# A change to a kernel

A Trainium2 kernel in raw Bass. Each change is traced through the code before it is run; then its result is given, and at the end why.

## The inputs

From the reference program:

~~~python
D_MODEL = 1024
BATCH = 1
SEQ = 256
DEPTH = 2
DEC_BATCH = 8
DEC_SEQ = 1
PAST_LEN = 2048
PAGE_SIZE = 128
N_MIX = 4
N_HEADS = 4
HEAD_DIM = 64
MIX_WIDTH = N_HEADS * HEAD_DIM
RWKV_W_RANK = 64
RWKV_A_RANK = 64
RWKV_G_RANK = 128
RWKV_COLS = 3 * MIX_WIDTH + RWKV_W_RANK + RWKV_A_RANK + RWKV_G_RANK
HGRN_COLS = 4 * MIX_WIDTH
RET_COLS = 4 * MIX_WIDTH
MLSTM_QK = 2 * MIX_WIDTH
MLSTM_COLS = 4 * MIX_WIDTH + 2 * N_HEADS
GATE_COLS = N_MIX * D_MODEL
IN_COLS = RWKV_COLS + HGRN_COLS + RET_COLS + MLSTM_COLS + GATE_COLS
MLSTM_CONV = 4
CHUNK = 64
RET_THETA = 10000.0
PEER_HEADS = 8
PEER_N_KEYS = 128
PEER_N_EXPERTS = PEER_N_KEYS * PEER_N_KEYS
PEER_TOPK = 16
PEER_QDIM = 128
PEER_QHALF = PEER_QDIM // 2
PEER_BLOCK = 256
NORM_EPS = 1e-6
RWKV_GN_EPS = 64e-5
HEAD_NORM_EPS = 1e-5
MASK_NEG = -1e30
LB_FLOOR = 1e-30
kernel_name = 'hybrid_rwkv7_hgrn2_retnet_mlstm_peer_step'
~~~

The reference program's inputs, by name, type and shape:

~~~text
x_prompt: float32 [1, 256, 1024]
x_sample: float32 [8, 1, 1024]
state_rwkv_shift: float32 [2, 8, 1024]
state_rwkv_S: float32 [2, 8, 4, 64, 64]
state_hgrn_S: float32 [2, 8, 4, 64, 64]
state_ret_S: float32 [2, 8, 4, 64, 64]
state_mlstm_conv: float32 [2, 8, 3, 512]
state_mlstm_C: float32 [2, 8, 4, 64, 64]
state_mlstm_n: float32 [2, 8, 4, 64]
state_mlstm_m: float32 [2, 8, 4]
ln1_g: float32 [2, 1024]
w_in: float32 [2, 1024, 8200]
rwkv_mu: float32 [2, 1024]
rwkv_w0: float32 [2, 256]
rwkv_w_up: float32 [2, 64, 256]
rwkv_a0: float32 [2, 256]
rwkv_a_up: float32 [2, 64, 256]
rwkv_g_up: float32 [2, 128, 256]
rwkv_k_k: float32 [2, 256]
rwkv_k_a: float32 [2, 256]
rwkv_r_k: float32 [2, 256]
rwkv_ln_g: float32 [2, 256]
rwkv_ln_b: float32 [2, 256]
hgrn_lb_logits: float32 [2, 256]
hgrn_norm_g: float32 [2, 256]
mlstm_conv_w: float32 [2, 4, 512]
mlstm_conv_b: float32 [2, 512]
mlstm_ig_b: float32 [2, 4]
mlstm_fg_b: float32 [2, 4]
mlstm_norm_g: float32 [2, 256]
w_branch: float32 [2, 4, 256, 1024]
w_out: float32 [2, 1024, 1024]
ln2_g: float32 [2, 1024]
peer_w_q: float32 [2, 1024, 1024]
peer_keys: float32 [2, 8, 2, 128, 64]
peer_u: float32 [2, 16384, 1024]
peer_v: float32 [2, 16384, 1024]
lnf_g: float32 [1024]
~~~

## The kernel

This version passes the check below. Parts that the changes do not touch are left out, as marked.

~~~python
from contextlib import ExitStack
import numpy as np
import concourse.bass as bass
from concourse import mybir
F32 = mybir.dt.float32
U32 = mybir.dt.uint32
ALU = mybir.AluOpType
ACT = mybir.ActivationFunctionType
AX_X = mybir.AxisListType.X
P = 128
D = 1024
KT = D // P
SEQ = 256
NS = 8
N = SEQ + NS
L = 2
# ... lines 17 to 19 left out
TT = SEQ // P
CH = 64
NCH = SEQ // CH
EXPERTS = 128 * 128
PH = 8
TOPK = 16
SLOTS = PH * TOPK
PAST = 2048
BLOCK = 2048
# ... lines 29 to 34 stand in the diff
GATES_AT = (3, 10, 2, 1)
VAR_BANKS = (0, 1, 4, 5, 6, 7, 0, 1)
BRANCH_BANKS = (0, 1, 4, 5)
BRANCH_SLOTS = (4, 0, 1, 2)
STRETCHES = (1, 3, 4, 5, 7, 8, 9, 11, 12, 13, 14, 16)
EXP_AT = (4, 13)
# ... lines 41 to 47 stand in the diff
PAR = dict(mu=(0, 8), w0=(8, 2), a0=(10, 2), kk=(12, 2), ka=(14, 2), rk=(16, 2), ln_g=(18, 2), ln_b=(20, 2),
           hg=(22, 2), mg=(24, 2), cw=(26, 16), cb=(42, 4), ln1=(46, 8), ln2=(54, 8), ig_b=(62, 1), fg_b=(63, 1))
NPAR = 64
NGLOB = 8 + 2 * L
V_F, V_K, V_Q, V_V, V_RW = 0, 3, 6, 9, 12
# ... lines 53 to 55 left out
def constants():
# ... lines 57 to 79 left out
    half = HD // 2
# ... lines 81 to 84 left out
    rot = np.zeros((P, P))
# ... lines 86 to 114 left out
    at, n = {}, 0
    for k, v in t.items():
        at[k] = (n, v.shape[1])
        n += v.shape[1]
    return np.concatenate([np.asarray(v, np.float32) for v in t.values()], 1).astype(np.float32), at, n
_, CONST_AT, NCONST = constants()
ARENA = 22352
def build(nc, A, O):
    with ExitStack() as ctx:
        def sb(name, shape, dt=F32):
            return ctx.enter_context(nc.sbuf_tensor(name, shape, dt))
        sems = {}
        def sem(name, per_layer=True):
            s = ctx.enter_context(nc.semaphore(name))
            if per_layer:
                sems[name] = s
            return s
        x = sb("x", [P, KT, N])
        const = sb("const", [P, NCONST])
# ... lines 134 to 144 left out
        m_old = sb("m_old", [4, NS])
        xn = sb("xn", [P, KT, N])
        ring = sb("ring", [P, 5, BLOCK])
# ... lines 148 to 156 left out
        ps = ctx.enter_context(nc.psum_tensor("ps", [P, 8, 512], F32))
        def C(name, n=None):
            a, w = CONST_AT[name]
            return const[:, a:a + (n or w)]
# ... lines 161 to 163 left out
        def carve(*shape, at=None, dt=F32):
            n = int(np.prod(shape))
            if at is None:
                at = top[0]
                top[0] += n
            assert at + n <= ARENA, (at, n)
            v = arena[:, at:at + n]
            if dt != F32:
                v = v.bitcast(dt)
            if len(shape) == 1:
                return v
            names = " ".join(f"d{i}" for i in range(len(shape)))
            return v.rearrange(f"p ({names}) -> p {names}", **{f"d{i}": s for i, s in enumerate(shape)})
# ... lines 177 to 186 left out
        loga, aa, kk, kn, kka, t1 = [carve(PR, N) for _ in range(6)]
# ... lines 188 to 195 left out
        xt = carve(8, P, at=RW * N + 8 * P)
        alt, kbt = carve(TT, 256), carve(TT, 256)
        vc = carve(NCH, 256)
        bv = carve(TT, 256, at=mix - 2 * PR * N)
# ... lines 200 to 212 left out
        rows = carve(10, N)
# ... lines 214 to 224 left out
        svt, svt2 = carve(PR, P), carve(PR, P)
# ... lines 226 to 229 left out
        po = carve(4, 2, HD)
        pn = carve(1)
        sa, sab = carve(HD), carve(HD)
        more_gates = carve(6, N)
        rs8 = carve(8, N, at=mix)
        fg8 = carve(8, N, at=mix + 8 * N)
        merged = carve(8, N, at=mix)
        used_up = [t for t in range(32) if t not in (HG + 6, HG + 7, RT + 6, RT + 7, ML + 6, ML + 7)]
        gates = [proj[:, t, :] for t in used_up] + [more_gates[:, t, :] for t in range(32 - len(used_up))]
        rstd = yy[:, 0, :]
        top[0] = 0
        xtok = carve(3, D)
        eidx = carve(TT, SLOTS)
        gate_w = carve(TT, SLOTS)
# ... lines 244 to 250 stand in the diff
        qpe = carve(PH, SEQ)
        qz = carve(PH, NS * PH)
        sc0 = carve(PH * 2, P)
        xrep = carve(KT, P)
# ... lines 255 to 261 stand in the diff
        v16 = carve(PH, 2, TOPK)
        i16 = carve(PH, 2, TOPK, dt=U32)
        i16f = carve(PH, 2, TOPK)
        t16 = carve(PH, TOPK)
        j16 = carve(PH, TOPK, dt=U32)
        ja, jb = carve(PH, TOPK, dt=U32), carve(PH, TOPK, dt=U32)
# ... lines 268 to 286 stand in the diff
        once = {name: sem(name, False) for name in ("sp_once", "pool_zero", "dve_lb", "act_lb")}
        def S(name):
            return once[name] if name in once else sems[name]
        w_full = [sem(f"w_full{j}", False) for j in range(5)]
        w_free = [sem(f"w_free{j}", False) for j in range(5)]
        bank_full = [sem(f"bank_full{j}", False) for j in range(8)]
        bank_free = [sem(f"bank_free{j}", False) for j in range(8)]
        value_full = [sem(f"value_full{j}", False) for j in range(VB)]
        out_done = sem("out_done")
# ... lines 296 to 307 stand in the diff
            steps = PE_STEPS if name.startswith("pe_") else ACT_STEPS
            return steps.index(name.split("_")[1]) + 1
        def take(e, s, n):
            e.wait_ge(s, n)
            e.sem_clear(s)
        class Own:
            def __init__(self, e, name):
                self.e, self.s, self.n = e, sem(name, False), 0
            def clear(self):
                self.e.sem_clear(self.s)
                self.n = 0
            def __call__(self, ins):
                ins.then_inc(self.s, 1)
                self.n += 1
                self.e.wait_ge(self.s, self.n)
# ... lines 323 to 330 stand in the diff
        def bc(ap, k, shape):
            return ap.unsqueeze(k).to_broadcast(shape)
        @block.sync
        def _(e):
            e.dma_start(x[:, :, :], A["x"]).then_inc(S("sp_once"), 16)
            e.dma_start(const[:, :], A["const"]).then_inc(S("sp_once"), 16)
            e.dma_start(glob[:, :], A["glob"]).then_inc(S("sp_once"), 16)
            with e.Fori(0, L) as l:
                def lay(name):
                    return A[name][bass.ds(l, 1)]
# ... lines 341 to 347 left out
                def block_of(j, n):
                    take(e, w_free[j], 1)
                    e.dma_start(ring[:, j, :], A["w"][bass.ds(n, 1)].rearrange("a p c -> p (a c)")).then_inc(w_full[j], 16)
                for j in range(4):
                    block_of(j, l * N_BLOCKS + j)
                e.wait_ge(S("act_step"), step("act_hv"))
# ... lines 354 to 358 left out
                def spread(u, v):
                    for q in range(2):
                        to = kv[q * HD:q * HD + HD, u % VB, :].rearrange("d (r t) -> d r t", r=PR)
                        e.dma_start(to, by_value[q, at1(v), :, :].to_broadcast([HD, PR, SEQ])).then_inc(value_full[u % VB], 16)
# ... lines 363 to 376 left out
                e.dma_start(O["p_hg"][bass.ds(l, 1)].rearrange("a p c -> p (a c)"), hfin[:, :, :].rearrange("p a b -> p (a b)")).then_inc(S("sp_hfin"), 16)
                e.wait_ge(S("dve_sbd"), NCH + 1)
                e.dma_start(O["p_rw"][bass.ds(l, 1)].rearrange("a p c -> p (a c)"), sbd[:, :, :].rearrange("p a b -> p (a b)")).then_inc(S("sp_rw"), 16)
# ... lines 380 to 384 left out
                e.wait_ge(S("act_step"), step("act_svt"))
                e.dma_start(O["scratch"][0:NGLA * NS, :], svt[0:NGLA * NS, :, :].rearrange("p a b -> p (a b)")).then_inc(S("sp_svw"), 16)
# ... lines 387 to 389 left out
                for n, v in enumerate((V_V, V_V + 1, V_V + 2, RW_V)):
                    src = O["scratch"][v * NS:(v + 1) * NS, :].rearrange("b (h c) -> (b h) c", c=HD)
                    e.dma_start(gvv[:, n, :], bc(src, 1, [32, 4, HD])).then_inc(S("sp_svr"), 16)
                e.wait_ge(S("dve_shift"), 1)
                e.dma_start(O["shift"][bass.ds(l, 1)].rearrange("a p c -> p (a c)"), out_shift[:, :, :].rearrange("p a b -> p (a b)")).then_inc(S("sp_out"), 16)
# ... lines 395 to 403 left out
                e.wait_ge(S("act_step"), step("act_conv"))
                e.wait_ge(S("dve_rows"), 1)
                for name, src in (("conv", out_conv[:, :, :, :].rearrange("p a b c -> p (a b c)")), ("m", out_m[:, :]),
                                  ("st", st[:, :, :, :].rearrange("p a b c -> p (a b c)")), ("st_n", st_n[:, :])):
                    e.dma_start(O[name][bass.ds(l, 1)].rearrange("a p c -> p (a c)"), src).then_inc(S("sp_out"), 16)
                e.wait_ge(S("dve_x"), KT)
                e.dma_start(keys[:, :, :].rearrange("p a b -> p (a b)"), lay("keys").rearrange("a p c -> p (a c)")).then_inc(S("sp_keys"), 16)
                e.wait_ge(S("dve_route"), 2)
                e.dma_start(O["scratch_i"][:, :], eidx_s[0:NS * PH, :]).then_inc(S("sp_sw"), 16)
                e.dma_start(O["scratch_g"][:, :], gate_s[0:NS * PH, :]).then_inc(S("sp_sw"), 16)
                e.wait_ge(S("sp_sw"), 32)
                e.dma_start(es, O["scratch_i"].rearrange("r (g j) -> (r g) j", j=8).bitcast(U32)).then_inc(S("sp_sr"), 16)
                e.dma_start(gs, O["scratch_g"].rearrange("r (g j) -> (r g) j", j=8)).then_inc(S("sp_sr"), 16)
# ... lines 417 to 430 left out
        def _(e):
            mm = e.matmul
            def bank(b, n=N, lo=0):
                return ps[:, b, lo:lo + n]
# ... lines 435 to 442 left out
            with e.Fori(0, L) as l:
                sum_squares(sqs, 1)
                e.wait_ge(S("dve_xn"), 1)
                def half_tile(t, half):
# ... lines 447 to 451 left out
                    for kt in range(4 * half, 4 * half + 4):
                        at = b * D + kt * P
# ... lines 454 to 459 left out
                nothing = C("zero", P)
# ... lines 461 to 471 left out
                def gate_tiles(n, banks=2):
                    for g in [next(gate) for _ in range(n)]:
# ... lines 474 to 477 left out
                        for kt in range(KT):
                            at = (g % 2) * D + kt * P
# ... lines 480 to 622 left out
                m.then_inc(S("pe_step"), 1)
# ... lines 624 to 636 left out
                m.then_inc(S("pe_step"), 1)
                e.wait_ge(S("act_step"), step("act_em"))
                causal(1, qr, kq, proj[:, ML + 4:ML + 6, :])
                e.wait_ge(S("dve_sv"), 1)
                e.wait_ge(S("act_step"), step("act_sv"))
# ... lines 642 to 644 left out
                m.then_inc(S("pe_step"), 1)
                gate_tiles(GATES_AT[0])
                e.wait_ge(S("dve_sa"), 1)
                mm(bank(7, HD), C("quads"), sa, start=True, stop=True).then_inc(S("pe_step"), 1)
# ... lines 649 to 652 left out
                mm(bank(5, 32, 128), pn.to_broadcast([P, P]), C("samples"), start=True, stop=True).then_inc(S("pe_step"), 1)
# ... lines 654 to 657 left out
                m.then_inc(S("pe_step"), 1)
                gate_tiles(GATES_AT[3])
                e.wait_ge(S("act_step"), step("act_ysq"))
                e.wait_ge(S("dve_yc"), 1)
                for t in range(8):
                    if t >= 6:
                        e.wait_ge(S("act_var"), t - 5)
                    mm(bank(VAR_BANKS[t]), C("headmean"), rs8[:, t, :], start=True, stop=True).then_inc(S("pe_var"), 1)
# ... lines 666 to 669 left out
                for o in range(KT):
# ... lines 671 to 673 left out
                    for m_, b in enumerate(BRANCH_BANKS):
                        take(e, bank_free[b], 1)
                        for k in range(2):
                            at = (o % 2) * D + (2 * m_ + k) * P
                            m = mm(bank(b), ring[:, j, at:at + P], yy[:, 2 * m_ + k, :], start=k == 0, stop=k == 1)
                        m.then_inc(bank_full[b], 1)
                e.wait_ge(S("dve_mg"), 1)
                def project(src, tag, done):
                    for o in range(KT):
# ... lines 683 to 687 left out
                        for kt in range(KT):
                            at = (o % 2) * D + kt * P
# ... lines 690 to 695 left out
                for o in range(KT + 1):
                    if o < KT:
# ... lines 698 to 701 left out
                        for kt in range(KT):
                            at = (o % 2) * D + kt * P
                            m = mm(bank(6 + o % 2), ring[:, o // 2, at:at + P], xn[:, kt, :], start=kt == 0, stop=kt == KT - 1)
                        m.then_inc(S("pe_wq"), 1)
                    if o:
                        h = o - 1
                        e.wait_ge(S("act_q"), 2 * o)
                        mm(bank(h // 2, 256, 256 * (h % 2)), qpe[:, h, 0:P], keys[:, h, :], start=True, stop=True).then_inc(S("pe_ps"), 1)
# ... lines 710 to 713 left out
                e.wait_ge(S("act_ps"), 5)
                for tt in range(3):
                    for g in range(2):
                        b = 2 + 2 * tt + g
                        for k in range(4):
                            kt = 4 * g + k
                            if tt < 2:
                                m = e.transpose(ps[:, b, k * P:k * P + P], xn[:, kt, tt * P:tt * P + P], C("ident"))
                            else:
                                m = mm(bank(b, P, k * P), xrep[:, kt, :], C("ident"), start=True, stop=True)
                m.then_inc(S("pe_step"), 1)
                e.wait_ge(S("act_step"), step("act_xt"))
# ... lines 726 to 738 stand in the diff
        def _(e):
            own = Own(e, "act_own")
            act = e.activation
            def bank(b, n=N, lo=0, p0=0, p1=P):
                return ps[p0:p1, b, lo:lo + n]
            def eps(i):
                a = CONST_AT["eps"][0]
                return const[:, a + i:a + i + 1]
            def root(k, to):
                e.wait_ge(S("pe_ss"), k)
                act(to, bank(0), ACT.Sqrt, bias=eps(0), scale=1.0 / D).then_inc(S("act_rt"), 1)
# ... lines 750 to 753 left out
            with e.Fori(0, L) as l:
# ... lines 755 to 758 left out
                def column_tile(t, dst):
                    b = t % 2
                    take(e, bank_full[b], 1)
                    act(dst, bank(b), ACT.Copy).then_inc(bank_free[b], 1)
# ... lines 763 to 769 left out
                with e.Fori(0, HD // 16) as i:
                    for u in range(16):
                        e.wait_ge(out_done, i * 16 + u + 1)
                        e.sem_inc(S("act_turn"), 1)
                        act(win[:, u % 4, :], const[:, bass.ds(CONST_AT["place"][0] + HD - 1 - i * 16 - u, P)], ACT.Copy).then_inc(win_full, 1)
# ... lines 775 to 783 left out
                def gate_tiles(n, banks=2):
                    for g in [next(gate) for _ in range(n)]:
                        b = banks + g % 2
                        take(e, bank_full[b], 1)
                        act(gates[g], bank(b), ACT.Sigmoid if g >= EARLY_GATES else ACT.Copy).then_inc(bank_free[b], 1)
# ... lines 789 to 793 left out
                e.wait_ge(S("pe_step"), step("pe_lr"))
# ... lines 795 to 797 left out
                for pr in range(PR):
                    act(gg[:, pr, :], bank(6 + pr), ACT.Copy).then_inc(S("act_wag"), 1)
# ... lines 800 to 802 left out
                e.wait_ge(S("pe_step"), step("pe_kk"))
# ... lines 804 to 807 left out
                e.wait_ge(S("dve_cum"), 1)
# ... lines 809 to 813 left out
                e.wait_ge(S("pe_step"), step("pe_tr"))
                e.wait_ge(S("pool_kz"), 1)
                for tt in range(TT):
                    src = bank(4, 256, 256 * tt)
# ... lines 818 to 823 left out
                e.wait_ge(S("pe_step"), step("pe_bv"))
                act(bv[:, :, :].rearrange("p a b -> p (a b)"), bank(2, 512), ACT.Copy).then_inc(S("act_step"), 1)
                for c in range(NCH):
                    e.wait_ge(S("pe_y"), c + 1)
                    act(yy[:, 0:2, c * CH:c * CH + CH], bank(5, 2 * CH).rearrange("p (a b) -> p a b", b=CH), ACT.Copy).then_inc(S("act_y"), 1)
                def causal(mixer):
# ... lines 830 to 832 left out
                    act(ktok[:, :, :].rearrange("p a b -> p (a b)"), bank(5, 512), ACT.Copy).then_inc(S("act_cv"), 1)
# ... lines 834 to 842 left out
                    act(sfin[:, :, :].rearrange("p a b -> p (a b)"), bank(6, 256), ACT.Copy).then_inc(S("act_co"), 1)
                    e.wait_ge(S("act_co"), mixer + 1)
                    e.dma_start(O["p_ret" if not mixer else "p_ml"][bass.ds(l, 1)].rearrange("a p c -> p (a c)"), sfin[:, :, :].rearrange("p a b -> p (a b)")).then_inc(S("sp_dfin"), 16)
                    if mixer:
                        e.dma_start(O["p_n"][bass.ds(l, 1)].rearrange("a p c -> p (a c)"), nfin).then_inc(S("sp_dfin"), 16)
                causal(0)
                e.wait_ge(S("pe_step"), step("pe_if"))
                act(rows[0:4, 0, :], ps[0:4, 2, 0:N], ACT.Identity, bias=V("ig_b")[0:4, :])
                act(rows[0:4, 1, :], ps[0:4, 3, 0:N], ACT.Identity, bias=V("fg_b")[0:4, :]).then_inc(S("act_step"), 1)
                e.wait_ge(S("dve_r1"), 1)
                own(act(rows[0:4, 3, :], rows[0:4, 2, :], ACT.Exp, scale=-1.0))
                act(rows[0:4, 3, :], rows[0:4, 3, :], ACT.Ln, bias=const[0:4, CONST_AT["eps"][0] + 3:CONST_AT["eps"][0] + 4]).then_inc(S("act_step"), 1)
# ... lines 855 to 857 left out
                e.wait_ge(S("dve_cv"), 1)
                for t in range(4):
                    dst, src = (qr, kq)[t // 2][:, t % 2, :], cv[:, t, :]
                    act(dst[:, 0:SEQ], src[:, 0:SEQ], ACT.Silu, bias=V("cb", t))
                    act(dst[:, SEQ:N], src[:, SEQ:288].rearrange("p (b j) -> p b j", j=4)[:, :, 3], ACT.Silu, bias=V("cb", t)).then_inc(S("act_silu"), 1)
# ... lines 863 to 867 left out
                e.wait_ge(S("pe_step"), step("pe_rows"))
# ... lines 869 to 872 left out
                e.wait_ge(S("dve_dt"), 1)
# ... lines 874 to 878 left out
                act(sv[:, :, V_V + 2, :], proj[:, ML + 4:ML + 6, SEQ:N], ACT.Copy).then_inc(S("act_step"), 1)
                e.wait_ge(S("pe_step"), step("pe_svt"))
                act(svt[0:NGLA * NS, :, :].rearrange("p a b -> p (a b)"), bank(5, 256, p1=NGLA * NS), ACT.Copy)
                act(svt2[0:(NVEC - NGLA) * NS, :, :].rearrange("p a b -> p (a b)"), bank(6, 256, p1=(NVEC - NGLA) * NS), ACT.Copy).then_inc(S("act_step"), 1)
# ... lines 883 to 902 left out
                for o in range(KT + 1):
                    if o < KT:
                        e.wait_ge(S("pe_wq"), o + 1)
                        act(qpe[:, o, :], bank(6 + o % 2, SEQ), ACT.Copy).then_inc(S("act_q"), 1)
                        own_cols = qz[:, o, :].rearrange("p (b h) -> p b h", h=PH)[:, :, o]
                        act(own_cols, bank(6 + o % 2, NS, SEQ), ACT.Copy).then_inc(S("act_q"), 1)
                        if o % 2:
                            e.sem_inc(w_free[o // 2], 1)
                    if o and o % 2 == 0:
                        b = o // 2 - 1
                        e.wait_ge(S("pe_ps"), o)
                        act(sc0[:, 4 * b:4 * b + 4, :].rearrange("p a b -> p (a b)"), bank(b, 512), ACT.Copy).then_inc(S("act_ps"), 1)
                e.wait_ge(S("pe_ps"), PH + 1)
                act(sc_s[0:NS * PH, :, :].rearrange("p a b -> p (a b)"), ps[0:NS * PH, 4, 0:256], ACT.Copy).then_inc(S("act_ps"), 1)
                e.wait_ge(S("pe_step"), step("pe_xt"))
                for tt in range(3):
                    for g in range(2):
                        i = act(xtok[:, tt, g * 512:g * 512 + 512], bank(2 + 2 * tt + g, 512), ACT.Copy)
                i.then_inc(S("act_step"), 1)
                e.wait_ge(S("pe_ps"), PH + 2)
                for b in range(4):
                    a = act(sc1[:, 4 * b:4 * b + 4, :].rearrange("p a b -> p (a b)"), bank(b, 512), ACT.Copy)
                a.then_inc(S("act_ps"), 1)
                def numerators(n, p1=P, nh=PH):
# ... lines 927 to 947 stand in the diff
        def _(e):
            own = Own(e, "pool_own")
            tt_ = e.tensor_tensor
            for t in (keyz, vpad, upad):
                n = len(t.shape) - 1
                names = " ".join(f"d{i}" for i in range(n))
                idx = tuple(slice(None) for _ in t.shape)
# ... lines 955 to 963 stand in the diff
                    for q in range(2):
                        h = slice(HD * q, HD * q + HD)
                        i = e.tensor_copy(keyz[h, n, q, :, :], src[h, :, :])
                    return i
                e.wait_ge(S("dve_hg"), 1)
                with e.Fori(0, HD // 4) as i:
                    own.clear()
# ... lines 971 to 977 left out
                e.wait_ge(S("dve_kr"), 1)
# ... lines 979 to 1006 left out
                own(tt_(big2, over_v(RW_KKA), bc(sab, 1, [P, 16, HD]), ALU.mult))
                own(tt_(rw, rw, big2, ALU.add))
                own(tt_(big2, over_v(RW_K), bc(gvv[:, 3, :], 1, [P, 16, HD]), ALU.mult))
                own(tt_(rw, rw, big2, ALU.add))
                own(tt_(big2, rw, over_v(RW_R), ALU.mult))
# ... lines 1012 to 1039 stand in the diff
            own = Own(e, "dve_own")
            tt_, ts, stt = e.tensor_tensor, e.tensor_scalar, e.scalar_tensor_tensor
            def bank(b, n=N, lo=0, p0=0, p1=P):
                return ps[p0:p1, b, lo:lo + n]
            def squares(sq_):
                tt_(sq_[:, :, :], x[:, :, :], x[:, :, :], ALU.mult).then_inc(S("dve_sq"), 1)
            def norm(k, gain):
                e.wait_ge(S("act_rt"), k)
                own(e.reciprocal(rstd, rstd))
                for kt in range(KT):
# ... lines 1050 to 1057 left out
            tt_(la, lg, bc(small[:, 0:2], 1, [P, L, PR]), ALU.subtract).then_inc(S("dve_lb"), 1)
# ... lines 1059 to 1065 left out
            with e.Fori(0, L) as l:
# ... lines 1067 to 1073 left out
                e.wait_ge(S("act_step"), step("act_hg"))
# ... lines 1075 to 1085 left out
                e.sem_inc(S("dve_hg"), 1)
# ... lines 1087 to 1102 left out
                e.wait_ge(S("act_step"), step("act_proj"))
# ... lines 1104 to 1118 left out
                tt_(t1, kk, kk, ALU.mult).then_inc(S("dve_kk2"), 1)
                e.wait_ge(S("act_step"), step("act_kk"))
# ... lines 1121 to 1135 left out
                tt_(kb, al, loga[:, :, 0:SEQ], ALU.subtract).then_inc(S("dve_cum"), 1)
# ... lines 1137 to 1140 left out
                e.wait_ge(S("act_step"), step("act_e"))
# ... lines 1142 to 1145 left out
                tt_(kb, kn[:, :, 0:SEQ], e_n, ALU.mult).then_inc(S("dve_kr"), 1)
# ... lines 1147 to 1159 left out
                e.tensor_copy(xt, ident8).then_inc(S("dve_inv"), 1)
# ... lines 1161 to 1176 left out
                for c in range(NCH):
# ... lines 1178 to 1185 left out
                    for pr in range(PR):
                        at = c * CH + CH - 1
# ... lines 1188 to 1228 left out
                for j in range(4):
                    for t in range(4):
                        w = V("cw", 4 * t + j)
                        src = cpad[:, t, j:j + 288]
# ... lines 1233 to 1256 left out
                for h in range(H):
                    src = bank(h // 2, SEQ, SEQ * (h % 2))
# ... lines 1259 to 1261 left out
                e.sem_inc(S("dve_dt"), 1)
# ... lines 1263 to 1293 left out
                e.wait_ge(S("pe_step"), step("pe_mean"))
# ... lines 1295 to 1299 left out
                e.wait_ge(S("act_step"), step("act_og"))
# ... lines 1301 to 1327 left out
                e.sem_inc(S("dve_mg"), 1)
# ... lines 1329 to 1333 left out
                e.wait_ge(S("dve_x"), KT)
# ... lines 1335 to 1354 left out
                def routing(n, p1, nh, scores_, to_idx, to_gate, ready):
                    cut = lambda t: t[0:p1, 0:nh]
                    v, ix, ixf, t_, j_ = cut(v16), cut(i16), cut(i16f), cut(t16), cut(j16)
                    vl, il = (t.rearrange("p a b c -> p (a b) c") for t in (v, ix))
                    def keys_of(lists, ready):
                        if ready:
                            e.wait_ge(S("act_ps"), ready)
# ... lines 1362 to 1383 left out
                    def finish():
# ... lines 1385 to 1390 left out
                        own(stt(cut(e1), cut(e1), 128.0, cut(e2), ALU.mult, ALU.add))
                        own(ts(to_idx.bitcast(U32), cut(e1).rearrange("p a b -> p (a b)"), layer_off[0:p1, 0:1], None, ALU.add))
# ... lines 1393 to 1395 left out
                        own(tt_(to_gate.rearrange("p (b c) -> p b c", c=TOPK), t_, bc(tsum[0:p1, 0:nh], 2, [p1, nh, TOPK]), ALU.mult))
                        e.sem_inc(S("dve_route"), 1)
                    if nh == 1:
                        return [lambda: (keys_of(range(2), ready(0)), candidates(range(1))), lambda: (weigh(), finish())]
                    return ([lambda g=g: keys_of(range(4 * g, 4 * g + 4), ready(g)) for g in range(4)]
# ... lines 1401 to 1481 stand in the diff
    import concourse.bacc as bacc
    from concourse.bass_utils import run_bass_kernel_spmd
    a = {k: np.asarray(v) for k, v in inputs.items()}
    def chan(z):
        z = np.moveaxis(z, -1, 0)
        return np.moveaxis(z.reshape((z.shape[0] // P, P) + z.shape[1:]), 1, 0)
    def per_layer(f):
        return np.stack([f(l) for l in range(L)])
    vec = lambda name: (lambda l: chan(a[name][l]).reshape(P, -1))
    tokens = np.concatenate([a["x_prompt"].reshape(SEQ, D), a["x_sample"].reshape(NS, D)])
# ... lines 1492 to 1527 left out
    w_gates = a["w_in"][:, :, 3 * D + 768:3 * D + 776]
    feed = dict(
        x=chan(tokens).reshape(P, -1), const=constants()[0],
        glob=np.concatenate([chan(a["lnf_g"]).reshape(P, -1), chan(a["hgrn_lb_logits"]).transpose(0, 2, 1).reshape(P, -1)], 1),
        par=per_layer(params), wa_up=np.concatenate([a["rwkv_w_up"], a["rwkv_a_up"]], 1), g_up=a["rwkv_g_up"],
        w_if=w_gates.reshape(L, KT, P, 8).transpose(0, 2, 1, 3).reshape(L, P, -1),
        st=per_layer(state),
        st_n=a["state_mlstm_n"].reshape(L, P, 16),
        st_shift=per_layer(lambda l: chan(a["state_rwkv_shift"][l]).reshape(P, -1)),
# ... lines 1537 to 1543 stand in the diff
    O["scratch"] = nc.dram_tensor("scratch", [NVEC * NS, 256], F32, kind="Internal").ap()
    O["scratch_v"] = nc.dram_tensor("scratch_v", [PR, P, SEQ], F32, kind="Internal").ap()
    O["scratch_i"] = nc.dram_tensor("scratch_i", [NS * PH, TOPK], F32, kind="Internal").ap()
    O["scratch_g"] = nc.dram_tensor("scratch_g", [NS * PH, TOPK], F32, kind="Internal").ap()
    A["x"] = A["x"].rearrange("p (a b) -> p a b", b=N)
    O["y"] = O["y"].rearrange("p (a b) -> p a b", b=N)
    build(nc, A, O)
    feed = {f"in_{k}": np.ascontiguousarray(feed[k]).reshape(INS[k]) for k in INS}
# ... lines 1552 to 1568 left out
~~~

## The check

Each version is built for the chip and then run in the instruction-level simulator with its race detector on. The run must end, and the outputs must be finite and agree with the reference within bounds. A version can fail by a data race, a semaphore race, a deadlock, NaN or inf, wrong values, a read of memory that it has not written, or a refusal by the build. The simulator fills memory that was never written with NaN and refuses most reads of bytes that still belong to an earlier tile.

## Change 1, to the kernel above

~~~diff
--- before.py
+++ after.py
@@ -29,6 +29,7 @@
 N_IN, N_MIXED = 32, 16
 N_BLOCKS = N_IN + 4 + 4 + 4
 VB = 8
+GR, SL = 4, 2
 HALF_AFTER = (0, 1, 2, 4, 5, 6, 8, 9, 10, 12, 13, 14)
 EARLY_GATES = 8
 RWKV_GATES = 4
@@ -41,7 +42,7 @@
 TILE_AFTER = HALF_AFTER[1::2]
 ATT = SEQ + P
 BIG = 3.0e38
-PE_STEPS = ("lr", "kk", "rk", "tr", "bv", "rot", "if", "rows", "svt", "sa", "po", "mean", "xt", "acc")
+PE_STEPS = ("lr", "kk", "rk", "tr", "bv", "rot", "if", "rows", "svt", "sa", "po", "mean", "xt")
 NORM_EPS, RWKV_EPS, HEAD_EPS = 1e-6, 64e-5, 1e-5
 HG, RW, RT, ML = 0, 8, 16, 24
 ACT_STEPS = ("hv", "hg", "proj", "lr", "kk", "e", "sv0", "vpad", "bv", "r0", "r2", "conv", "em", "dt", "sv", "svt", "og", "ysq", "xt")
@@ -244,7 +245,7 @@
         eidx_s, gate_s = carve(TOPK), carve(TOPK)
         es, gs = carve(8, dt=U32), carve(8)
         sc_s = carve(2, P)
-        urows = carve(8, D)
+        low_rows = carve(4, 2 * D)
         peer0 = top[0]
         top[0] -= 8 * D
         keys = carve(PH, 256)
@@ -255,7 +256,6 @@
         assert top[0] <= peer0
         top[0] = peer0
         sc1 = carve(PH * 2, P)
-        acc1 = [carve(D, at=peer0 + k * D) for k in range(2)]
         sc2 = carve(PH * 2, P)
         cand = carve(PH, TOPK, TOPK)
         oh = carve(PH, TOPK, TOPK, at=top[0] - PH * TOPK * TOPK)
@@ -268,19 +268,19 @@
         jaf, jbf = carve(PH, TOPK), carve(PH, TOPK)
         e1, e2 = carve(PH, TOPK), carve(PH, TOPK)
         tsum = carve(PH)
-        hid, hge, wgt = [carve(2, 4) for _ in range(3)]
-        ixu = carve(2, 4, dt=U32)
-        ixv = carve(2, 4, dt=U32)
-        acc = [carve(D)] + acc1
+        hid, hge = [carve(GR, SL) for _ in range(2)]
+        ix = carve(GR, SL, dt=U32)
+        dg = carve(GR * SL, P)
         assert top[0] <= ARENA
-        vrows = ring[:, 0:4, :].rearrange("p a (b c) -> p (a b) c", b=2)
+        def row(k):
+            return low_rows[:, k, :] if k < 4 else ring[:, k - 4, :]
         for name in (
                 "act_co act_cv act_ps act_q act_rt act_silu act_step act_top act_turn act_var act_wa act_wag act_y "
-                "dve_acc dve_att dve_cm dve_cum dve_cv dve_dt dve_hg dve_inv dve_kk2 dve_kr dve_kw dve_mg dve_pm "
+                "dve_att dve_cm dve_cum dve_cv dve_dt dve_hg dve_inv dve_kk2 dve_kr dve_kw dve_mg dve_pm "
                 "dve_po dve_qk dve_qz dve_r dve_r1 dve_rk dve_route dve_rows dve_sa dve_sbd dve_shift dve_sq dve_sv "
                 "dve_top dve_u dve_x dve_xn dve_xs dve_yc dve_yn dve_yy "
                 "pe_cf pe_cm pe_co pe_ctr pe_hg pe_ks pe_p pe_ps pe_s pe_sc pe_ss pe_y pe_step pe_t pe_u pe_var pe_wo "
-                "pe_wq "
+                "pe_wq pe_acc pe_xa act_acc "
                 "pool_gla pool_hf pool_kz pool_rw pool_sa pool_st pool_turn "
                 "sp_dfin sp_hfin sp_keys sp_out sp_par sp_rw sp_sr sp_svr sp_svw sp_sw sp_vw ").split():
             sem(name)
@@ -296,12 +296,11 @@
         win_full = sem("win_full")
         ss_full = sem("ss_full")
         qs_full = sem("qs_full")
-        u_full = [sem(f"u_full{j}", False) for j in range(2)]
-        v_full = [sem(f"v_full{j}", False) for j in range(2)]
-        u_free = [sem(f"u_free{j}", False) for j in range(2)]
-        v_free = [sem(f"v_free{j}", False) for j in range(2)]
-        hid_full = [sem(f"hid_full{j}", False) for j in range(2)]
-        hid_gelu = [sem(f"hid_gelu{j}", False) for j in range(2)]
+        row_full = [sem(f"row_full{j}", False) for j in range(GR)]
+        row_free = [sem(f"row_free{j}", False) for j in range(GR)]
+        hid_full = [sem(f"hid_full{j}", False) for j in range(GR)]
+        hid_gelu = [sem(f"hid_gelu{j}", False) for j in range(GR)]
+        dg_full = [sem(f"dg_full{j}", False) for j in range(GR)]
         arrive = sem("arrive", False)
         go = {e: sem(f"go_{e}", False) for e in ("pe", "act", "dve", "pool")}
         def step(name):
@@ -323,8 +322,6 @@
         def layer_end(e, name):
             e.sem_inc(arrive, 1)
             take(e, go[name], 1)
-        GROUPS = 2 * SEQ // P * 16 // 2
-        assert GROUPS == 32
         block = ctx.enter_context(nc.Block())
         def at1(v):
             return slice(v, v + 1) if isinstance(v, int) else bass.ds(v, 1)
@@ -726,13 +723,43 @@
                 for h in range(PH):
                     m = mm(bank(h // 2, 256, 256 * (h % 2)), qpe[:, h, P:SEQ], keys[:, h, :], start=True, stop=True)
                 m.then_inc(S("pe_ps"), 1)
-                e.wait_ge(S("dve_acc"), 1)
+                def weighted(g, tt):
+                    take(e, dg_full[g], 1)
+                    for j in range(SL):
+                        k = SL * g + j
+                        for half in range(2):
+                            m = mm(bank(2 * tt + half, 512), dg[:, k, :], row(k)[:, D + 512 * half:D + 512 * half + 512],
+                                   start=False, stop=False, skip_group_check=True)
+                    m.then_inc(row_free[g], 1)
+                def open_sum(tt):
+                    for half in range(2):
+                        mm(bank(2 * tt + half, 512), nothing, const[:, 0:512], start=True, stop=False)
+                def close_sum(tt):
+                    for half in range(2):
+                        m = mm(bank(2 * tt + half, 512), nothing, const[:, 0:512], start=False, stop=True)
+                    m.then_inc(S("pe_acc"), 1)
+                def turned(tt, banks):
+                    e.wait_ge(S("act_acc"), tt + 1)
+                    for kt in range(KT):
+                        m = e.transpose(ps[:, banks + kt // 4, (kt % 4) * P:(kt % 4) * P + P], xtok[:, tt, kt * P:kt * P + P], C("ident"))
+                    m.then_inc(S("pe_xa"), 1)
+                e.wait_ge(S("act_ps"), 6)
                 for tt in range(TT):
-                    for kt in range(KT):
-                        e.transpose(ps[:, 2 * tt + kt // 4, (kt % 4) * P:(kt % 4) * P + P], acc[tt][:, kt * P:kt * P + P], C("ident"))
+                    open_sum(tt)
+                    with e.Fori(0, 16) as _i:
+                        for g in range(GR):
+                            weighted(g, tt)
+                    close_sum(tt)
+                turned(0, 6)
+                open_sum(2)
+                for g in range(GR):
+                    weighted(g, 2)
+                close_sum(2)
+                turned(1, 0)
+                e.wait_ge(S("act_acc"), 3)
                 for kt in range(KT):
-                    m = mm(bank(4, NS, NS * kt), acc[2][:, kt * P:kt * P + P], C("group"), start=True, stop=True)
-                m.then_inc(S("pe_step"), 1)
+                    m = mm(bank(2, NS, NS * kt), xtok[:, 2, kt * P:kt * P + P], C("group"), start=True, stop=True)
+                m.then_inc(S("pe_xa"), 1)
                 layer_end(e, "pe")
             sum_squares(sqs, 1)
         @block.scalar
@@ -927,21 +954,30 @@
                     e.wait_ge(S("dve_top"), n)
                     act(t16[0:p1, 0:nh, :], t16[0:p1, 0:nh, :], ACT.Exp).then_inc(S("act_top"), 1)
                 numerators(1)
-                def gelu(h):
-                    take(e, hid_full[h], 1)
-                    act(hge[:, h, :], hid[:, h, :], ACT.Gelu).then_inc(hid_gelu[h], 1)
+                def gelu(g):
+                    take(e, hid_full[g], 1)
+                    act(hge[:, g, :], hid[:, g, :], ACT.Gelu).then_inc(hid_gelu[g], 1)
                 def gelus(lo, hi):
                     with e.Fori(lo, hi) as _i:
-                        gelu(0)
-                        gelu(1)
+                        for g in range(GR):
+                            gelu(g)
+                def sums_out(tt):
+                    e.wait_ge(S("pe_acc"), tt + 1)
+                    for half in range(2):
+                        m = act(xtok[:, tt, 512 * half:512 * half + 512], bank(2 * tt + half, 512), ACT.Copy)
+                    m.then_inc(S("act_acc"), 1)
                 gelus(0, EXP_AT[0])
                 numerators(2, NS * PH, 1)
                 gelus(EXP_AT[0], EXP_AT[1])
                 numerators(3)
                 gelus(EXP_AT[1], 16)
-                gelus(0, 16)
-                gelu(0)
-                gelu(1)
+                gelus(0, 1)
+                sums_out(0)
+                gelus(1, 16)
+                for g in range(GR):
+                    gelu(g)
+                sums_out(1)
+                sums_out(2)
                 layer_end(e, "act")
             root(1, rstd)
         @block.gpsimd
@@ -955,9 +991,8 @@
                 i = e.memset(t[idx].rearrange(f"p {names} -> p ({names})"), 0.0)
                 i.then_inc(S("pool_zero"), 1)
             e.wait_ge(S("pool_zero"), 3)
-            for j in range(2):
-                e.sem_inc(u_free[j], 1)
-                e.sem_inc(v_free[j], 1)
+            for g in range(GR):
+                e.sem_inc(row_free[g], 1)
             with e.Fori(0, L) as l:
                 own.clear()
                 def by_head(n, src):
@@ -1012,28 +1047,23 @@
                 e.sem_inc(S("pool_st"), 1)
                 e.sem_inc(S("pool_rw"), 1)
                 e.wait_ge(S("act_ps"), 6)
-                u_rows = A["peer_u"]
-                v_rows = A["peer_v"]
                 own.clear()
-                def fetch(h, src, table, rows_, ix, full, free):
-                    take(e, free[h], 1)
-                    own(e.tensor_copy(ix[:, h, :], src))
-                    for j in range(4):
-                        e.indirect_dma_start(out=rows_[:, 4 * h + j, :], out_offset=None, in_=table,
-                                             in_offset=bass.IndirectOffsetOnAxis(ap=ix[:, h, j:j + 1], axis=0)).then_inc(full[h], 16)
+                def fetch(g, src):
+                    take(e, row_free[g], 1)
+                    own(e.tensor_copy(ix[:, g, :], src))
+                    for j in range(SL):
+                        e.indirect_dma_start(out=row(SL * g + j), out_offset=None, in_=A["uv"],
+                                             in_offset=bass.IndirectOffsetOnAxis(ap=ix[:, g, j:j + 1], axis=0)).then_inc(row_full[g], 16)
                 for tt in range(TT):
                     e.wait_ge(S("dve_route"), 3 if tt else 1)
                     with e.Fori(0, 16) as i:
                         own.clear()
-                        for h in range(2):
-                            src = eidx[:, tt, bass.ds(i * 8 + 4 * h, 4)].bitcast(U32)
-                            fetch(h, src, u_rows, urows, ixu, u_full, u_free)
-                            fetch(h, src, v_rows, vrows, ixv, v_full, v_free)
+                        for g in range(GR):
+                            fetch(g, eidx[:, tt, bass.ds(i * 8 + SL * g, SL)].bitcast(U32))
                     own.clear()
                 e.wait_ge(S("sp_sr"), 32)
-                for h in range(2):
-                    fetch(h, es[:, 4 * h:4 * h + 4], u_rows, urows, ixu, u_full, u_free)
-                    fetch(h, es[:, 4 * h:4 * h + 4], v_rows, vrows, ixv, v_full, v_free)
+                for g in range(GR):
+                    fetch(g, es[:, SL * g:SL * g + SL])
                 layer_end(e, "pool")
         @block.vector
         def _(e):
@@ -1401,81 +1431,67 @@
                             + [lambda: candidates(range(4)), lambda: candidates(range(4, 8)), weigh, finish])
                 for part in routing(1, P, PH, sc0, eidx[:, 0, :], gate_w[:, 0, :], lambda g: g + 1):
                     part()
-                own(e.memset(acc[0], 0.0))
-                def dots(h, tt, nth):
-                    e.wait_ge(u_full[h], nth * 64)
-                    for j in range(4):
-                        i = stt(urows[:, 4 * h + j, :], urows[:, 4 * h + j, :], 1.0, xtok[:, tt, :], ALU.mult, ALU.mult, accum_out=hid[:, h, j:j + 1])
-                    own(i)
-                    e.sem_inc(u_free[h], 1)
-                    e.sem_inc(hid_full[h], 1)
-                def weights(h, gates_):
-                    take(e, hid_gelu[h], 1)
-                    own(tt_(wgt[:, h, :], hge[:, h, :], gates_, ALU.mult))
-                def sums(h, tt, nth):
-                    e.wait_ge(v_full[h], nth * 64)
-                    for j in range(4):
-                        own(stt(acc[tt], vrows[:, 4 * h + j, :], wgt[:, h, j:j + 1], acc[tt], ALU.mult, ALU.add))
-                    e.sem_inc(v_free[h], 1)
-                per = GROUPS + 1
+                def dots(g, tt):
+                    take(e, row_full[g], 16 * SL)
+                    for j in range(SL):
+                        u = row(SL * g + j)[:, 0:D]
+                        i = stt(u, u, 1.0, xtok[:, tt, :], ALU.mult, ALU.mult, accum_out=hid[:, g, j:j + 1])
+                    i.then_inc(hid_full[g], 1)
+                def diagonals(g, gate_of):
+                    take(e, hid_gelu[g], 1)
+                    for j in range(SL):
+                        i = ts(dg[:, SL * g + j, :], C("ident"), hge[:, g, j:j + 1], gate_of(j), ALU.mult, ALU.mult)
+                    i.then_inc(dg_full[g], 1)
                 for tt in range(TT):
-                    nth = lambda i: l * per + (tt * 16 + 1) + i
-                    gw = lambda i, h: gate_w[:, tt, bass.ds(i * 8 + 4 * h, 4)]
-                    own.clear()
-                    dots(0, tt, nth(0))
-                    dots(1, tt, nth(0))
-                    weights(0, gate_w[:, tt, 0:4])
-                    sums(0, tt, nth(0))
-                    def experts(i):
-                        own.clear()
-                        dots(0, tt, nth(i))
-                        weights(1, gw(i - 1, 1))
-                        sums(1, tt, nth(i - 1))
-                        dots(1, tt, nth(i))
-                        weights(0, gw(i, 0))
-                        sums(0, tt, nth(i))
+                    def before(i, g):
+                        return lambda j: gate_w[:, tt, at1(i * 8 + SL * g + j)]
+                    def experts(i, first=False):
+                        for g in range(GR):
+                            dots(g, tt)
+                            if g:
+                                diagonals(g - 1, before(i, g - 1))
+                            elif not first:
+                                diagonals(GR - 1, before(i - 1, GR - 1))
                     parts, ends = [], (1, 16)
                     if tt == 0:
                         parts = (routing(2, NS * PH, 1, sc_s, eidx_s[0:NS * PH, :], gate_s[0:NS * PH, :], lambda g: 5)
                                  + routing(3, P, PH, sc1, eidx[:, 1, :], gate_w[:, 1, :], lambda g: 6))
                         ends = STRETCHES
                         assert len(parts) == len(ends) - 2
+                    experts(0, True)
                     for k, (lo, hi) in enumerate(zip(ends, ends[1:])):
                         if hi - lo > 1:
                             with e.Fori(lo, hi) as i:
                                 experts(i)
                         else:
                             experts(lo)
-                        own.clear()
                         if k < len(parts):
+                            own.clear()
                             parts[k]()
                             if k == len(parts) - 1:
-                                own(e.memset(acc[1], 0.0))
-                                own(e.memset(acc[2], 0.0))
                                 own(ts(layer_off[:, :], layer_off[:, :], float(EXPERTS), None, ALU.add))
-                    weights(1, gate_w[:, tt, 124:128])
-                    sums(1, tt, nth(15))
-                last = (l + 1) * per
+                    diagonals(GR - 1, before(15, GR - 1))
                 e.wait_ge(S("sp_sr"), 32)
-                dots(0, 2, last)
-                dots(1, 2, last)
-                for h in range(2):
-                    weights(h, gs[:, 4 * h:4 * h + 4])
-                    sums(h, 2, last)
-                e.sem_inc(S("dve_acc"), 1)
-                e.wait_ge(S("pe_step"), step("pe_acc"))
+                for g in range(GR):
+                    dots(g, 2)
+                    if g:
+                        diagonals(g - 1, lambda j: gs[:, SL * (g - 1) + j:SL * (g - 1) + j + 1])
+                diagonals(GR - 1, lambda j: gs[:, SL * (GR - 1) + j:SL * (GR - 1) + j + 1])
+                own.clear()
                 for tt in range(TT):
+                    e.wait_ge(S("pe_xa"), tt + 1)
                     for g in range(2):
                         d = x[:, 4 * g:4 * g + 4, tt * P:tt * P + P]
-                        tt_(d, d, bank(2 * tt + g, 512).rearrange("p (a b) -> p a b", b=P), ALU.add)
-                own(tt_(x[:, :, SEQ:N], x[:, :, SEQ:N], bank(4, NS * KT).rearrange("p (a b) -> p a b", b=NS), ALU.add))
+                        tt_(d, d, bank((6, 0)[tt] + g, 512).rearrange("p (a b) -> p a b", b=P), ALU.add)
+                e.wait_ge(S("pe_xa"), 3)
+                own(tt_(x[:, :, SEQ:N], x[:, :, SEQ:N], bank(2, NS * KT).rearrange("p (a b) -> p a b", b=NS), ALU.add))
                 layer_end(e, "dve")
             own.clear()
             squares(sqs)
             norm(1, lambda kt: glob[:, kt:kt + 1])
 INS = dict(x=[P, KT * N], const=[P, NCONST], glob=[P, NGLOB], par=[L, P, NPAR], wa_up=[L, P, 256], g_up=[L, P, 256],
            w_if=[L, P, KT * 8], st=[L, P, 4 * 16 * HD], st_n=[L, P, 16], st_shift=[L, P, 8 * NS], st_conv=[L, P, 4 * NS * 3],
-           m_old=[L, 4, NS], keys=[L, P, PH * 256], w=[L * N_BLOCKS, P, BLOCK], peer_u=[L * EXPERTS, D], peer_v=[L * EXPERTS, D])
+           m_old=[L, 4, NS], keys=[L, P, PH * 256], w=[L * N_BLOCKS, P, BLOCK], uv=[L * EXPERTS, 2 * D])
 OUTS = dict(y=[P, KT * N], shift=[L, P, 8 * (NS + 1)], conv=[L, P, 4 * (NS + 1) * 3], m=[L, 4, NS + 1], st=[L, P, 4 * 16 * HD],
             st_n=[L, P, 16], p_rw=[L, P, 2 * P], p_ret=[L, P, 2 * P], p_ml=[L, P, 2 * P], p_n=[L, P, PR], p_hg=[L, P, HD * PR])
 def kernel(**inputs):
@@ -1537,7 +1553,7 @@
         st_conv=per_layer(lambda l: chan(a["state_mlstm_conv"][l]).reshape(P, -1)),
         m_old=a["state_mlstm_m"].transpose(0, 2, 1),
         keys=per_layer(keyblocks), w=np.concatenate([blocks(l) for l in range(L)]),
-        peer_u=a["peer_u"].reshape(L * EXPERTS, D), peer_v=a["peer_v"].reshape(L * EXPERTS, D))
+        uv=np.concatenate([a["peer_u"].reshape(L * EXPERTS, D), a["peer_v"].reshape(L * EXPERTS, D)], 1))
     nc = bacc.Bacc("TRN2", target_bir_lowering=False, num_devices=1)
     A = {k: nc.dram_tensor(f"in_{k}", INS[k], F32, kind="ExternalInput").ap() for k in INS}
     O = {k: nc.dram_tensor(f"out_{k}", OUTS[k], F32, kind="ExternalOutput").ap() for k in OUTS}
~~~

### Trace

1. The hunks, in order.
- Constants: `GR, SL = 4, 2` is new; `"acc"` leaves the end of `PE_STEPS`.
- Arena: `low_rows = carve(4, 2 * D)` replaces `urows`; `acc1` goes; `hid`, `hge`, `ix` become 4 by 2; `dg = carve(GR * SL, P)` is new; `row(k)` maps 0..3 to `low_rows` and 4..7 to `ring[:, 0..3]`.
- Semaphores: `dve_acc` goes; `pe_acc pe_xa act_acc` come per layer; `row_full/row_free/hid_full/hid_gelu/dg_full` come four each.
- PE: `open_sum`, `weighted`, `close_sum`, `turned` on banks 0..7.
- ACT: `gelu(g)` and `sums_out(tt)`, which writes `xtok`.
- Pool: one indirect gather from `A["uv"]` per row.
- DVE: `dots`, `diagonals`, and final adds from banks 6,7 / 0,1 / 2.
- Feed: `uv` is [L*EXPERTS, 2*D].

2. Space. `low_rows` is 4*2048 = 8192 elements and `urows` was 8*1024 = 8192, so `peer0` is unmoved. At the tail, out go 24 (`hid, hge, wgt`), 16 (`ixu, ixv`) and 1024 (`acc`), 1064 in all; in come 16, 8 and 1024, 1048 in all. The sum falls by 16, and `assert top[0] <= ARENA` holds if it held before.

3. Does `low_rows` land on live data? It overlays `keys`, `qpe`, `qz`, `sc0`, `xrep`. Pool waits `act_ps` 6; ACT's increments are 4 for `sc0`, 1 for `sc_s`, 1 for `sc1`, the last after `pe_ps` PH+2. So PE is finished with `keys`, `qpe`, `qz` and `xrep`. DVE reads `sc0` in routing 1, and pool waits `dve_route` 1, raised in `finish` after the reads. The `ring[0..3]` rows were last read by the `wq` matmuls, earlier than `pe_ps` PH+2 in PE order.

4. One slot by hand, g = 0. Pool's initial `row_free[0]` is 1; `take` brings 0; two gathers add 16 each. DVE `take(e, row_full[g], 16 * SL)` needs 32 and clears. The last `stt` raises `hid_full[0]`; ACT takes it and raises `hid_gelu[0]`; DVE takes it and raises `dg_full[0]`; PE takes it and `m.then_inc(row_free[g], 1)` fires on the second row's second half. Only then can trip 1 gather. A middle trip starts at the same values. Each semaphore has one increment between two takes, so no two increments meet one wait. Per layer there are 16+16+1 = 33 takes and 33 PE increments; the 1 left over serves the next layer's first fetch.

5. Reuse within the ring of step 4: `ix[g]` is rewritten after `row_free`, hence after the gathers that read it finished. `hid[g]` is rewritten after `row_full`, behind the Gelu that read it. `hge[g]` and `dg[g]` likewise follow their readers. DVE's in-place `u` covers columns 0..1023 and PE reads 1024..2047, disjoint bytes. PE's matmuls complete in program order, as the Trainium skill states for TensorE, so the increment on the last matmul covers the earlier three. For DVE's two `stt` before one increment, the skill gives ScalarE, VectorE and GpSimd strict FIFO queues, which covers the first.

6. PSUM groups. `open_sum(0)` waits `act_ps` 6, after ACT emptied banks 0..3; banks 2..7 of the `xt` transposes were emptied before `act_step` "xt", waited earlier on PE. It writes zero*const with `start=True` over all 512 columns and 128 partitions of banks 0 and 1. The skill's PSUM page says a `first_mm` clears the bits for that whole bank and quadrants, then sets them as it writes; the 64 later `weighted` calls have `start=False` and add. No other `start` falls in those banks before `close_sum`. Banks for tt = 1 are 2,3 and for tt = 2 are 4,5. The zero operand `nothing` comes from the passing code; the constants' values are in omitted lines, but an infinity or a NaN there would be needed to spoil 0*x.

7. Bank conflicts between engines. While ACT reads 0,1 in `sums_out(0)`, PE writes 2,3. `turned(0, 6)` writes 6,7, idle since `xt`. DVE reads 6,7 after `pe_xa` 1; PE then writes 4,5, 0,1 and 2. `turned(1, 0)` waits `act_acc` 2, so ACT has left 0,1. The last product writes bank 2 after `act_acc` 3, so ACT has left 2 to 5. DVE reads 0,1 after `pe_xa` 2 while PE writes bank 2: different banks. No pair shares one.

8. Does `sums_out` overwrite `xtok` while `dots` still reads it? `pe_acc` 1 follows group 63 of tt = 0, which needs its `dg_full`, its Gelu and its `hid_full`. All `dots` on `xtok[:, 0, :]` are behind that. The same chain holds for tiles 1 and 2. The first read of `xtok` by `dots` follows pool's `act_ps` 6, which ACT raises after the `xt` copies.

9. Deadlock, at the interleaved routing. ACT runs trips 0..3 of Gelu, then `numerators(2, ...)`. DVE's part 1, the weigh of routing 2, follows stretch (3,4), so dots of trips 0..3 are issued by then; Gelu of trip 3 needs nothing later. Part 8, the weigh of routing 3, follows stretch (12,13); ACT has Gelu through trip 12 before `numerators(3)`. Both agree. The parts number 2 + 8 = 10 and `len(ends) - 2` is 10. The exact place of the `dve_top` increment is left out.

10. Deadlock, at the tile boundary. ACT does `gelus(0, 1)` of tt = 1 before `sums_out(0)`. Those need four `dots` of tile 1, whose rows need `row_free` from tile 0's last trip; PE supplies it before `close_sum(0)`, needing only Gelu already done. PE goes on to tile 1 without waiting on `act_acc`. At the end, PE's `turned(0, 6)` needs `act_acc` 1 only, and ACT's tile 2 Gelus precede `sums_out(1)`, already enabled by `pe_acc` 2. `turned(1, 0)` comes after `close_sum(2)`. No cycle appears.

11. Counts of `Own`. `experts` no longer calls `own`, so its loops leave the count alone; `own.clear()` stands before each part and before the last add. Every call waits for itself, so a clear finds nothing pending.

12. Layer end. A `sem_inc(arrive)` is not a completion signal, so unfinished work is the question. PE's last product is covered by DVE's `pe_xa` 3 before DVE arrives; ACT's last copies by PE's `act_acc` 3; the gathers by `row_full`. The final DVE add is under `own`. Next-layer writes over `ring` and `dg` follow the barrier.

13. Operands. `ts` takes two [P,1] pointers, `hge` and `gate_w`, both fp32 and so of the same dtype, as the VectorE page demands of two pointer scalars. The gate pointer has a register offset through `at1`; the Trainium skill does not say whether a scalar pointer may. The lambdas over `g` are called at once. The moving operand is 512 fp32 into one bank, within the limit.

14. Values. `dg` is ident*gelu*gate, diagonal, so its transpose is itself and PE yields sum of weight times v per token. `uv` joins u and v on axis 1, matching 0:D and D:2D. Tile 2 goes through `C("group")` as before.

15. Weighing: no fault was met. The riskiest new access is ACT's overwrite of `xtok` in `sums_out`, closed by `e.wait_ge(S("pe_acc"), tt + 1)`. What remains is the register-offset scalar pointer at build. The forecast is a pass.

Verdict before the run: it passes the check (chance of passing: 80 in 100).

### Result

The version deadlocked.

~~~text
DeadlockException: Deadlock detected!
simulate(): machine quiescent with 5 timeline(s) still parked — deadlock:
  The program has branches, so an instruction said to be still to come may never run.
  Core 0: PL is stuck at I-3366 (DMACopy, kernel.py:1055): it waits for descriptor-ring space: Sem228 is 0 and must be >= 448.
  Core 0: DVE is stuck at I-5317 (ISA, kernel.py:311): row_full0 (Sem227) is 16 and must be >= 32. PL I-3363 (DMACopy, kernel.py:1055) adds 16 on each pass of its loop, and PL is stuck in that loop at I-3366; 5 more instructions would add to it.
  Core 0: SP is stuck at I-741 (ISA, kernel.py:419): arrive (Sem247) is 0 and must be >= 4. PL I-3535 (EventSemaphore, just before kernel.py:311) would add 1, but comes 85 instructions after I-3366, where PL is stuck; 3 more instructions would add to it.
  Core 0: PE is stuck at I-2334 (ISA, kernel.py:311): dg_full3 (Sem246) is 0 and must be >= 1. DVE I-4568 (TensorScalarPtr, kernel.py:1443) adds 1 on each pass of its loop, and DVE is stuck in that loop at I-5317; 14 more instructions would add to it.
  Core 0: ACT is stuck at I-3122 (ISA, kernel.py:311): hid_full0 (Sem235) is 0 and must be >= 1. DVE I-4521 (TensorScalarPtr, kernel.py:1438) adds 1 on each pass of its loop, and DVE is stuck in that loop at I-5317; 14 more instructions would add to it.
~~~

## Trying a fix

PL waits for descriptor-ring space until Sem228 reaches 448 and finds 0. `row_full0` is Sem227, and four such semaphores are declared in sequence, so Sem228 is likely `row_full1`. One trip adds 2 * 16 = 32 to it, so 448 is 14 trips summed: the ring wait uses a running total. The new line `take(e, row_full[g], 16 * SL)` clears that total on every trip, so it never exceeds 32. PL then cannot issue the second gather of slot 0. DVE sees 16 of 32, and ACT, PE and SP wait behind it. The removed `wait_ge(u_full[h], nth * 64)` never cleared. The repair must keep the total and have DVE wait for it. This is the only printed take of a semaphore raised by a GpSimd DMA.

~~~diff
--- before.py
+++ after.py
@@ -1432,6 +1432,6 @@
                 for part in routing(1, P, PH, sc0, eidx[:, 0, :], gate_w[:, 0, :], lambda g: g + 1):
                     part()
-                def dots(g, tt):
-                    take(e, row_full[g], 16 * SL)
+                def dots(g, tt, i=0):
+                    e.wait_ge(row_full[g], (l * (2 * 16 + 1) + (tt * 16 + 1) + i) * (16 * SL))
                     for j in range(SL):
                         u = row(SL * g + j)[:, 0:D]
@@ -1448,5 +1448,5 @@
                     def experts(i, first=False):
                         for g in range(GR):
-                            dots(g, tt)
+                            dots(g, tt, i)
                             if g:
                                 diagonals(g - 1, before(i, g - 1))
~~~

Each slot receives 33 pairs per layer, so trip i of tile tt needs `l * 33 + tt * 16 + 1 + i` times 32; tile 2 gives 33 pairs and the kernel ends at 66 * 32 = 2112. The ring wait then depends only on gathers that finish unaided. The next pair still follows `row_free`, hence the DVE wait, so the counting is race-free. The main risk is a second fault in layer 1 or the final sums, which the deadlock hid. Chance of passing: 85 in 100.

The patched version passed the check.

The run confirms that, with `row_full` left to grow, both layers end and the outputs agree; the patched version was not run on a chip. The message's numbers settle that Sem228 is `row_full1`: `row_full0` is Sem227, `hid_full0` is Sem235, and four `row_full` and then four `row_free` are declared from Sem227 on. The patch cures the fault. It adds no wait and gives up no overlap that the change set out to gain, since `row_free` still admits each fetch. The feared second fault did not show. Both hunks ran together, so neither is proven alone.

## Why change 1 failed

The wait for descriptor-ring space reads the completion semaphore of Pool's gathers as a running total, so that semaphore must not be cleared while such waits still count on it. The rule is read from the message, which asks for 448 on a semaphore that stands at 0, and the patch, which keeps the total and passes, bears it out. Before the change, no printed line cleared `u_full` or `v_full`, and `nth` grew across tiles and layers. The Trainium skill's page on DMA places the Pool rings in a limited SBUF carveout; harm on a chip is unsettled and not run.

The trace in hindsight. Step 4 went wrong. It quoted `take(e, row_full[g], 16 * SL)` as a wait that needs 32 "and clears", and checked only that the increments and the takes of a slot balance. It assumed that `dots` is the sole user of `row_full`, so that clearing is free. Step 10's "No cycle appears" followed only the waits written in the kernel, and did not ask what else holds Pool's gathers back.

The removed lines showed the difference. The old code used `take` on `u_free`, `hid_full` and `hid_gelu`, yet on the gather semaphores it wrote `e.wait_ge(u_full[h], nth * 64)` and `e.wait_ge(v_full[h], nth * 64)`, with `per` and `l` carried across layers and no clear. The patched version returns to such a count.

Step 4 also says that each semaphore has one increment between two takes; `row_full` gets two, of 16 each. The open doubt of step 13 did not stop the build: the program reached the simulator, and the patched version passed with that pointer unchanged.

To carry over. When a change clears the completion semaphore of Pool's DMAs while more of them are still to be issued, check whether the descriptor ring's space wait counts on that same semaphore.
